# A change to a kernel

A Trainium2 kernel in raw Bass. Each change is traced through the code before it is run; then its result is given, and at the end why.

## The inputs

From the reference program:

~~~python
D_MODEL = 1024
BATCH = 1
SEQ = 2048
DEPTH = 1
D_MIX = D_MODEL
D_REC = D_MIX // 2
D_ATT = D_MIX - D_REC
N_LRU_BLOCKS = 8
LRU_BLOCK = D_REC // N_LRU_BLOCKS
LRU_C = 8.0
CONV_WIDTH = 4
HEAD_DIM = 64
N_HEADS = D_ATT // HEAD_DIM
DILATED_PATTERNS = ((128, 1), (512, 4), (2048, 16))
ROPE_THETA = 10000.0
NORM_EPS = 1e-6
NEG_INF = -1e30
D_IN_PROJ = 2 * D_REC + 4 * D_ATT
SPLIT_IDX = (D_REC, 2 * D_REC, 2 * D_REC + D_ATT, 2 * D_REC + 2 * D_ATT, 2 * D_REC + 3 * D_ATT)
DEPTH_2 = 2
GRID_W = 64
CTX_LEN = 256
BRANCH = 256
MIX_WIDTH = 4 * BRANCH
CONV_K = 3
ATT_HEADS = 4
ATT_KV_HEADS = 2
Q_BLOCK = 128
HG_HEADS = 4
HG_DK = BRANCH // HG_HEADS
HG_DV = BRANCH // HG_HEADS
HG_CHUNK = 64
FN_GROUPS = 4
FN_DIM = BRANCH // FN_GROUPS
EPS = 1e-6
IN_SPLITS = (256, 256, 256, 256,
             256, 128, 128, 256,
             256, 256, 256, 256, 256,
             256, 256)
IN_COLS = 3584
_drawn_inputs = setup_inputs
def setup_inputs(seed=0):
    out = dict(first_inputs(seed))
    for name, value in second_inputs(seed + 1).items():
        if name != "x":
            out[name + "_2"] = value
    return out
def setup_inputs(seed=0):
    import zlib
    import numpy as np
    out = dict(_drawn_inputs(seed))
    spreads = {}
    factors = {'conv_b': 3.954,
     'b_rg_a': 30.417,
     'b_rg_x': 8.0,
     'ctx_2': 8.0,
     'c_ctx_2': 8.0,
     'b_mod_2': 2.754,
     'q_norm_g_2': 8.0,
     'k_norm_g_2': 8.0,
     'hgrn_lb_2': 6.21,
     'hgrn_norm_g_2': 4.027}
    for name, (base, spread) in spreads.items():
        noise = np.random.default_rng([zlib.crc32(name.encode()), seed]).standard_normal(out[name].shape)
        drawn = base * np.exp(spread * noise) if base else spread * noise
        out[name] = __import__('jax').numpy.asarray(drawn.astype(out[name].dtype))
    for name, factor in factors.items():
        out[name] = (out[name] * factor).astype(out[name].dtype)
    return out
~~~

## The kernel

This version passes the check below. Parts that the changes do not touch are left out, as marked.

~~~python
from contextlib import ExitStack, contextmanager
import numpy as np
import concourse.bass as bass
from concourse import mybir
F32 = mybir.dt.float32
F32R = mybir.dt.float32r
I32 = mybir.dt.int32
ALU = mybir.AluOpType
ACT = mybir.ActivationFunctionType
AXX = mybir.AxisListType.X
P = 128
D = 1024
S = 2048
KT = D // P
NT = S // P
CH = 512
GC = 256
EPS = 1e-6
# ... lines 19 to 29 left out
    def at(self, n):
        return self.base + n
class Env:
    def __init__(self, nc, A):
        self.nc, self.A = nc, A
# ... lines 35 to 41 left out
    def sem(self, name):
        if name not in self.sems:
            if self.free:
                self.sems[name] = self.free.pop()
            else:
                self.made += 1
                self.sems[name] = Sem(self.stack.enter_context(self.nc.semaphore(f"{name}_{self.made}")))
        return self.sems[name]
# ... lines 50 to 52 left out
    def stage(self):
        before = set(self.sems)
        yield
        self.retire(*sorted(n for n in self.sems if n not in before and n not in LASTING))
    def sb(self, ctx, name, shape, dt=F32):
        self.n_names += 1
        return ctx.enter_context(self.nc.sbuf_tensor(f"{name}_{self.n_names}", shape, dt))
    def sb_over(self, name, shape, dt, offset):
        self.n_names += 1
        return self.nc.alloc_sbuf_tensor_at(f"{name}_{self.n_names}", shape, dt, offset=offset)
    def banks(self, ctx, name, n):
        self.n_names += 1
        return [ctx.enter_context(self.nc.psum_tensor(f"{name}{i}_{self.n_names}", [P, CH], F32)) for i in range(n)]
    def load_groups(self, eng, upto):
        for g in range(self.loaded, min(upto, len(self.groups))):
            if g >= 2:
                eng.wait_ge(self.sem("w_used").h, g - 1)
            ap, c0 = self.groups[g]
            eng.dma_start(self.wring[:, g % 2, :, :],
                          ap[:, c0:c0 + GC].rearrange("(k p) c -> p k c", p=P)).then_inc(self.sem(f"w_loaded{g % 2}").h, 16)
        self.loaded = max(self.loaded, min(upto, len(self.groups)))
# ... lines 74 to 78 left out
        self.eng, self.sem, self.n = eng, sem, 0
# ... lines 80 to 86 left out
    nc, A = env.nc, env.A
# ... lines 88 to 95 left out
    place, tile, at = {}, 0, 0
    for name, _, n in rows:
# ... lines 98 to 102 left out
    env.place = place
# ... lines 104 to 107 left out
    ld, tr, ev = env.sem("vec_loaded"), env.sem("vec_turned"), env.sem("vec_copied")
# ... lines 109 to 126 left out
        pt = env.banks(ctx, "ps_cols", 1)[0]
        ps2 = pm[3]
        block = ctx.enter_context(nc.Block())
# ... lines 130 to 160 left out
            def turn(g):
                pe.wait_ge(rc.h, 2 * g + 2)
                for m in range(4):
                    mm = pe.transpose(pt[:, 4 * g + m:4 * g + m + 1], row[0:1, g, m * P:(m + 1) * P], env.ident[0:1, 0:1])
                mm.then_inc(tn.h, 1)
# ... lines 166 to 282 left out
def stage_norm(env, hT, pieces, rows=None):
    nc = env.nc
    tiles, groups = [], []
    for src, n, col0, mod in pieces:
# ... lines 287 to 292 left out
    sq, ms, rs, xn, tb = env.sem("x_squared"), env.sem("x_mean"), env.sem("x_rstd"), env.sem("x_normed"), env.sem("x_turned")
    ev = [env.sem("turn_copied_act"), env.sem("turn_copied_dve")]
# ... lines 295 to 298 left out
        junk = env.sb(ctx, "x_junk", [P, 2, D])
        st = env.sb(ctx, "x_stat", [P, 3, len(tiles)])
        ps = [env.banks(ctx, "ps_turn_a", 2), env.banks(ctx, "ps_turn_d", 2)]
        block = ctx.enter_context(nc.Block())
        @block.sync
        def _(sp):
            for i, (src, t) in enumerate(tiles):
                if i < RX and rows is not None:
                    continue
                if i >= RX:
                    sp.wait_ge(tb.h, tb.at(8 * group_of[i - RX] + 8))
                sp.dma_start(x[:, i % RX, :], src[t * P:(t + 1) * P, :]).then_inc(xl[i % RX].h, 16)
            env.load_groups(sp, env.next_group + 2)
# ... lines 312 to 329 left out
        def _(pool):
            for i in range(len(tiles)):
                pool.wait_ge(ms.h, ms.at(i + 1))
                pool.tensor_tensor(st[:, 2, i:i + 1], st[:, 1, i:i + 1], env.mhalf[:, :], ALU.pow).then_inc(rs.h, 1)
# ... lines 334 to 342 left out
            def mean(i):
                dve.wait_ge(sq.h, sq.at(i + 1))
                dve.tensor_scalar(st[:, 1, i:i + 1], st[:, 0, i:i + 1], 1.0 / D, EPS, ALU.mult, ALU.add).then_inc(ms.h, 1)
# ... lines 346 to 358 left out
        def _(pe):
            for gi, (g0, m, col, mod) in enumerate(groups):
                pe.wait_ge(xn.h, xn.at(g0 + m))
                for k in range(KT):
                    n = 4 * gi + k // 2
                    if n >= 2:
                        pe.wait_ge(ev[k % 2].h, ev[k % 2].at(n - 1))
                    for j in range(m):
                        mm = pe.transpose(ps[k % 2][n % 2][:, j * P:(j + 1) * P],
                                          x[:, (g0 + j) % RX, k * P:(k + 1) * P], env.ident[:, :])
                    mm.then_inc(tb.h, 1)
# ... lines 370 to 372 left out
    for s_, c_ in ((sq, n), (ms, n), (rs, n), (xn, n), (tb, 8 * g), (ev[0], 4 * g), (ev[1], 4 * g)):
        s_.base += c_
def stage_recurrent(env, hT, yaT, sumsq, ya_d):
    nc, A = env.nc, env.A
# ... lines 377 to 396 left out
        block = ctx.enter_context(nc.Block())
# ... lines 398 to 498 left out
        def _(pool):
            pool.memset(wg[:, :, :, :], 0.0).then_inc(env.sem("wg_zero").h, 1)
            for c in range(CT):
                pool.wait_ge(sg.h, sg.at((2 * c + 2) * NCH))
                pool.wait_ge(cv.h, cv.at(c + 1))
                pool.tensor_tensor(ii[:, :], ii[:, :], xc[:, :], ALU.mult).then_inc(ix.h, 1)
# ... lines 505 to 539 left out
    for s_, c_ in ((xe, CT * NCH), (ge, CT * NCH), (pm_x, CT * NCH), (pm_g, CT * NCH), (cv, CT), (gm, 2 * CT * NCH),
                   (sg, 2 * CT * NCH), (ab, 2 * CT), (sd, CT), (rt, CT), (ix, CT), (yd, CT), (y2, CT), (ss, CT)):
# ... lines 542 to 551 left out
    fhs, fls, whs, wls, stp = (env.sem(n) for n in ("features_high", "features_low", "weights_high", "weights_low", "step_mm"))
    av, rd, st = env.sem("plain_out"), env.sem("rope_read"), env.sem("rope_sum")
# ... lines 554 to 564 left out
        wl = [env.sb_over("weights_low", [P, KT, CH], F32R, at + B16) for at in w_at]
# ... lines 566 to 569 left out
        pt = env.banks(ctx, "ps_qk", 4)
        block = ctx.enter_context(nc.Block())
        tiles = lambda x: [ps[2 * (x % 2) + i] for i in range(2)]
        @block.sync
        def _(sp):
            for x in range(2 * NC):
                j, q = divmod(x, NC)
                if q == 0:
                    env.load_groups(sp, g0 + 2 * j + 4)
                sp.wait_ge(av.h, av.at(2 * x + 2))
                rows = (v_d, gb_d)[j].rearrange("(t p) c -> p t c", p=P)
                sp.dma_start(rows[:, 2 * q:2 * q + 2, :], vb[j][:, x % NRO, :, :]).then_inc(dv[x % NRO].h, 16)
            env.load_groups(sp, g0 + 8)
            for i in range(NRO):
                sp.wait_ge(dv[i].h, dv[i].at(16 * (2 * NC // NRO)))
        @block.tensor
        def _(pe):
            def turn(y):
                pe.wait_ge(st.h, st.at(2 * (y + 1)))
                for h in range(2):
                    n = 2 * y + h
                    if n >= 4:
                        pe.wait_ge(tc.h, tc.at(n - 3))
                    for pr in range(2):
                        for i in range(2):
                            c = (2 * h + pr) * P
                            mm = pe.transpose(pt[n % 4][:, (2 * pr + i) * P:(2 * pr + i + 1) * P],
                                              a_[:, (2 * y + i) % NRN, c:c + P], env.ident[:, :])
                    mm.then_inc(tq.h, 1)
# ... lines 599 to 733 left out
        def _(pool):
            for r in range(4 * NC):
                pool.wait_ge(rd.h, rd.at(r + 1))
                pool.tensor_tensor(a_[:, r % NRN, :], a_[:, r % NRN, :], b_[:, r % 2, :], ALU.add).then_inc(st.h, 1)
    for s_, c_ in ((fhs, NS), (fls, NS), (whs, 16), (wls, 16), (stp, NS), (av, 4 * NC), (rd, 4 * NC), (st, 4 * NC), (tq, 4 * NC),
                   (tc, 4 * NC), (yst, 16 * CT)):
# ... lines 740 to 743 left out
def stage_dilated(env, vspace, QT, KTt, v_d, res_d, mod_d, yaT, ya_d):
# ... lines 745 to 766 left out
    ms = [env.sem("mod2_stored0"), env.sem("mod2_stored1")]
    yld = env.sem("ya_loaded")
    with ExitStack() as ctx:
        V = vspace[:, :, :].rearrange("p (b x) s -> p b (x s)", b=2).rearrange("p b (t c) -> p b t c", c=H1 * HD)
# ... lines 771 to 780 left out
        pt = env.banks(ctx, "ps_pt", 2)
        pv = env.banks(ctx, "ps_pv", 2)
        block = ctx.enter_context(nc.Block())
# ... lines 784 to 845 left out
            def turn(u):
                w = plan[u][5]
                pe.wait_ge(ex.h, ex.at(4 * (u + 1)))
                for b in range(2):
                    if u >= 1:
                        c = (tc0, tc1)[b]
                        pe.wait_ge(c.h, c.at(u))
                    for j in range(2):
                        for x in range(w):
                            mm = pe.transpose(pt[b][:, (j * w + x) * P:(j * w + x + 1) * P],
                                              pr[:, u % 2, 2 * b + j, x * P:(x + 1) * P], env.ident[:, :])
                    mm.then_inc(tm.h, 1)
# ... lines 858 to 966 left out
    for s_, c_ in (*((ml[i], 16 * len(range(i, MH, NM))) for i in range(NM)), (mu, MH), (mk, U), (cw, 1), (yld, 16 * CT), (ms[0], 16 * MH), (ms[1], 16 * MH),
                   (smm, U), (sm_, 4 * U), (ex, 4 * U), (tm, 2 * U), (tc0, U), (tc1, U), (pvm, U), (pvc, U),
                   (vl[0], 32), (vl[1], 16), (rs[0], 16 * (U // 4)), (rs[1], 16 * (U // 4))):
        s_.base += c_
def stage_output1(env, yaT, sumsq, res_d, gb_d, gate, h_d, gate_d, mod_d):
    nc, A = env.nc, env.A
# ... lines 973 to 978 left out
    wl = [env.sem(f"wo_loaded{i}") for i in range(4)]
    whs, wls, rai, ra = env.sem("wo_high"), env.sem("wo_low"), env.sem("ra_mean"), env.sem("ra_ready")
    mn, wx, rm, ad, yb = (env.sem(n) for n in ("min_ready", "weight_exp", "rows_weighted", "rows_added", "yb_done"))
    yah, yal, tm, tch, tcl = (env.sem(n) for n in ("ya_high", "ya_low", "yb_turned", "yb_high", "yb_low"))
    sqy, iny, pwy, sqm, inm, pwm = (env.sem(n) for n in ("yb_sq", "yb_mean", "yb_rstd", "mix_sq", "mix_mean", "mix_rstd"))
    mma, mmb, pa, pb, st = (env.sem(n) for n in ("out_a", "out_b", "out_a_scaled", "out_b_added", "out_sum"))
# ... lines 985 to 987 left out
        whi = env.sb(ctx, "w_out_high", [P, KT, D], F32R)
        wlo = env.sb(ctx, "w_out_low", [P, KT, D], F32R)
# ... lines 990 to 995 left out
        junk = env.sb(ctx, "junk", [P, o + D])
# ... lines 997 to 1011 left out
        block = ctx.enter_context(nc.Block())
# ... lines 1013 to 1076 left out
            def turn(t):
                pe.wait_ge(yb.h, yb.at(t + 1))
                if t >= 1:
                    pe.wait_ge(tcl.h, tcl.at(t))
                for j in range(4):
                    mm = pe.transpose(pT[:, j * P:(j + 1) * P], ybn[:, t % 2, j * P:(j + 1) * P], env.ident[:, :])
                mm.then_inc(tm.h, 1)
# ... lines 1084 to 1243 left out
    for s_, c_ in (*((x, 32) for x in wl), (whs, KT), (wls, KT), (rai, 1), (ra, 1), (mn, NT), (wx, NT), (rm, NT), (ad, 2 * NT),
                   (yb, NT), (yah, NT), (yal, NT), (tm, NT), (tch, NT), (tcl, NT), (sqy, NT), (iny, NT), (pwy, NT), (sqm, NT),
                   (inm, NT), (pwm, NT), (mma, NT), (mmb, NT), (pa, 2 * NT), (pb, 2 * NT), (st, NT), (mu, 1), (md, 32), (gcs, 2),
                   (gtn, 1), (gdn, 64), *((hs[i], 16 * len(range(i, NT, NX))) for i in range(NX)),
                   *((ld[i], 64 * len(range(i, NT, NB))) for i in range(NB)),
                   *((xld[i], 16 * len(range(i, NT, NB))) for i in range(NB))):
        s_.base += c_
CTX = 256
W = S + CTX
# ... lines 1253 to 1257 left out
        self.env, self.hT, self.jobs, self.g0 = env, hT, jobs, env.next_group
# ... lines 1259 to 1262 left out
        self.wl = env.sb(ctx, "weights_low", [P, KT, GC], F32R)
        self.ps = env.banks(ctx, "ps_proj", 8)
        names = ("features_high", "features_low", "weights_high", "weights_low", "step_mm")
        self.fhs, self.fls, self.whs, self.wls, self.stp = (env.sem(n) for n in names)
# ... lines 1267 to 1277 left out
        env, KS, NB = self.env, self.KS, self.NB
# ... lines 1279 to 1301 left out
        env, KS, NB = self.env, self.KS, self.NB
# ... lines 1303 to 1328 left out
        env, KS, NB = self.env, self.KS, self.NB
# ... lines 1330 to 1362 left out
        for s_, c_ in ((self.fhs, n), (self.fls, n), (self.whs, 2 * g), (self.wls, 2 * g), (self.stp, n)):
            s_.base += c_
        for e, s_ in self.out.items():
# ... lines 1366 to 1371 left out
        block = ctx.enter_context(nc.Block())
# ... lines 1373 to 1381 left out
        def _(sp):
            env.load_groups(sp, proj.g0 + 3 + 1)
        @block.tensor
        def _(pe):
            proj.tensor(pe)
        @block.scalar
        def _(act):
            proj.scalar(act, take)
        @block.vector
        def _(dve):
            proj.vector(dve, None)
# ... lines 1393 to 1395 left out
def stage_hgrn_scan(env, layer, d, hT, qT, vN, oT, out_ctx):
    nc, A = env.nc, env.A
# ... lines 1398 to 1402 left out
    PH, SKEW, RS = 11, 5, 8
# ... lines 1404 to 1409 left out
    with ExitStack() as ctx:
# ... lines 1411 to 1416 left out
        st = env.sb(ctx, "state", [P, 2, RS, HD])
# ... lines 1418 to 1423 left out
        block = ctx.enter_context(nc.Block())
# ... lines 1425 to 1434 left out
        def _(sp):
            env.load_groups(sp, g + 1 + 1)
# ... lines 1437 to 1471 left out
            def turn(s, pr):
                n = steps[s][1]
                pe.wait_ge(up[pr].h, up[pr].at(ups(s + 1)))
                if s + 1 < NSTEP:
                    pe.wait_ge(sg[pr].h, sg[pr].at(2 * s + 4))
                for i in range(n):
                    mm = pe.transpose(pf[pr][:, i * P:(i + 1) * P], kb[:, s % 2, pr, i * P:(i + 1) * P], env.ident[:, :])
                mm.then_inc(tm[pr].h, 1)
# ... lines 1480 to 1595 left out
        def _(dve):
# ... lines 1597 to 1613 left out
            def keep(s, pr, ph):
# ... lines 1615 to 1618 left out
                for h in range(2):
# ... lines 1620 to 1622 left out
                    ins = dve.copy_predicated(dst, mask, src)
                ins.then_inc(cp[pr].h, 1)
            for pr, s, ph in slots():
                col, n = steps[s]
# ... lines 1627 to 1669 left out
        for s_, c_ in ((pj, NSTEP), (sg, 2 * NSTEP), (fl, 2 * NSTEP if layer == 1 else 0), (pd, 7 * NSTEP), (sc, 8 * (NSTEP - off)),
                       (up, ups(NSTEP)), (cp, 6 * (NSTEP - off)), (ca, 2 * (NSTEP - off)), (tm, NSTEP), (tc, NSTEP),
                       (um, NSTEP), (su, WT), (om, NSTEP - off), (oc, NSTEP - off), (qs, NSTEP - off)):
# ... lines 1673 to 1675 left out
def stage_hgrn_norm(env, layer, oT, zT, chunks):
    nc = env.nc
    units = [(pr, c) for pr in range(2) for c in chunks]
    sq, mm_, rt, rc, sd, yo = (env.sem(n) for n in ("o_squared", "o_mean", "o_root", "o_recip", "o_scaled", "o_gated"))
    with ExitStack() as ctx:
# ... lines 1681 to 1683 left out
        block = ctx.enter_context(nc.Block())
        gains = env.cols("hgrn_norm_g_2", 4)
        @block.scalar
        def _(act):
            for u in range(len(units) + 1):
                if u < len(units):
# ... lines 1690 to 1692 left out
                    act.activation(o2[:, u % 2, 0:n], oT[:, pr, c0:c0 + n], ACT.Square).then_inc(sq.h, 1)
                if u >= 1:
# ... lines 1695 to 1699 left out
                    act.activation(rr[:, v % 2, 0:n], ps[v % 2][:, 0:n], ACT.Sqrt, bias=env.eps[:, :]).then_inc(rt.h, 1)
        @block.tensor
        def _(pe):
            for u, (pr, (c0, n)) in enumerate(units):
                pe.wait_ge(sq.h, sq.at(u + 1))
                if u >= 2:
                    pe.wait_ge(rt.h, rt.at(u - 1))
                pe.matmul(ps[u % 2][:, 0:n], env.headmean[:, :], o2[:, u % 2, 0:n], start=True, stop=True).then_inc(mm_.h, 1)
        @block.vector
        def _(dve):
            for u, (pr, (c0, n)) in enumerate(units):
                o = oT[:, pr, c0:c0 + n]
                dve.wait_ge(rt.h, rt.at(u + 1))
                dve.reciprocal(rr[:, u % 2, 0:n], rr[:, u % 2, 0:n]).then_inc(rc.h, 1)
                dve.wait_ge(rc.h, rc.at(u + 1))
                dve.scalar_tensor_tensor(out=o, in0=o, scalar=gains[:, 2 * layer + pr:2 * layer + pr + 1],
                                         in1=rr[:, u % 2, 0:n], op0=ALU.mult, op1=ALU.mult).then_inc(sd.h, 1)
        @block.gpsimd
        def _(pool):
            for u, (pr, (c0, n)) in enumerate(units):
                o = oT[:, pr, c0:c0 + n]
                pool.wait_ge(sd.h, sd.at(u + 1))
                pool.tensor_tensor(o, o, zT[:, pr, c0:c0 + n], ALU.mult).then_inc(yo.h, 1)
    for s_ in (sq, mm_, rt, rc, sd, yo):
        s_.base += len(units)
def stage_qkv2(env, layer, hT, q_d, room, spare, KA, KB, VN, qtiles):
    nc, A = env.nc, env.A
# ... lines 1727 to 1729 left out
    NQ, NK = 3, 4
    mmd, nrm, rp, st = env.sem("proj_mm"), env.sem("qk_normed"), env.sem("rope_read"), env.sem("rope_sum")
    sq, mn, pw, vv = env.sem("qk_sq"), env.sem("qk_mean"), env.sem("qk_rstd"), env.sem("v_kept")
    tq, kh, kl = env.sem("k_turned"), env.sem("k_high"), env.sem("k_low")
    qs = [env.sem(f"q_stored{i}") for i in range(NQ)]
    with ExitStack() as ctx:
# ... lines 1736 to 1739 left out
        take, at = {}, 0
# ... lines 1741 to 1744 left out
        nn, ta, tb, qn, nat = ring("nn", 2), ring("ta", 2), ring("tb", 2), ring("qn", NQ), ring("nat", NK)
        cs = spare[:, 0:64 * NT].rearrange("p (i t e) -> p i t e", i=2, t=NT)
        ps = env.banks(ctx, "ps_proj", 4)
        pt = env.banks(ctx, "ps_k", NK)
        block = ctx.enter_context(nc.Block())
        ld = env.sem("axial_loaded")
        @block.sync
        def _(sp):
            sp.dma_start(cs[:, :, :, :], A["k_axial"]).then_inc(ld.h, 16)
            sp.dma_start(gn[:, 0, :], A["q_norm_g_2"][layer:layer + 1, :].to_broadcast([P, HD])).then_inc(ld.h, 16)
            sp.dma_start(gn[:, 1, :], A["k_norm_g_2"][layer:layer + 1, :].to_broadcast([P, HD])).then_inc(ld.h, 16)
            env.load_groups(sp, g0 + 2)
            for t in range(qtiles):
                sp.wait_ge(st.h, st.at(t + 1))
                sp.dma_start(q_d[t * P:(t + 1) * P, :], qn[:, t % NQ, :]).then_inc(qs[t % NQ].h, 16)
            env.load_groups(sp, g0 + 2 + 1)
            for i in range(NQ):
                sp.wait_ge(qs[i].h, qs[i].at(16 * len(range(i, qtiles, NQ))))
        @block.tensor
        def _(pe):
            def turn(u):
                g, t, nh = units[u]
                if g == 0:
                    return
                pe.wait_ge(st.h, st.at(u + 1))
                if t >= NK:
                    pe.wait_ge(kl.h, kl.at(t - NK + 1))
                for kv in range(2):
                    mm = pe.transpose(pt[t % NK][:, kv * P:(kv + 1) * P], nat[:, t % NK, kv * P:(kv + 1) * P], env.ident[:, :])
                mm.then_inc(tq.h, 1)
            for u, (g, t, nh) in enumerate(units):
                w = env.group_here(pe, g0 + g)
                if u >= 4:
                    pe.wait_ge(nrm.h, nrm.at(u - 3))
                    pe.wait_ge(sq.h, sq.at(u - 3))
# ... lines 1780 to 1784 left out
                mm.then_inc(mmd.h, 1)
                if u + 1 == NU or units[u + 1][0] != g:
                    pe.wait_ge(mmd.h, mmd.at(u + 1))
# ... lines 1788 to 1793 left out
        def _(act):
            def high(u):
# ... lines 1796 to 1806 left out
                act.activation(KA[HD:P, 1, ts], pt[t % NK][HD:P, P:2 * P], ACT.Copy).then_inc(kh.h, 1)
# ... lines 1808 to 1810 left out
            for u, (g, t, nh) in enumerate(units):
                act.wait_ge(mmd.h, mmd.at(u + 1))
                if u >= 2:
                    act.wait_ge(mn.h, mn.at(u - 1))
                act.activation(s2[:, u % 2, 0:nh * HD], ps[u % 4][:, 0:nh * HD], ACT.Square).then_inc(sq.h, 1)
# ... lines 1816 to 1822 left out
        def _(dve):
            link = Link(dve, env.sem("dve_chain"))
            dve.wait_ge(ld.h, ld.at(48))
            def mean(u):
                nh = units[u][2]
                dve.wait_ge(sq.h, sq.at(u + 1))
                link(dve.tensor_reduce(ss[:, 0, u, 0:nh], s2[:, u % 2, 0:nh * HD].rearrange("p (h e) -> p h e", e=HD),
                                       AXX, ALU.add))
                dve.tensor_scalar(ss[:, 1, u, 0:nh], ss[:, 0, u, 0:nh], 1.0 / HD, EPS, ALU.mult, ALU.add).then_inc(mn.h, 1)
# ... lines 1832 to 1841 left out
            for u, (g, t, nh) in enumerate(units):
# ... lines 1843 to 1847 left out
                dve.wait_ge(pw.h, pw.at(u + 1))
                if u >= 2:
                    dve.wait_ge(st.h, st.at(u - 1))
# ... lines 1851 to 1855 left out
                if t >= NT:
                    dve.tensor_tensor(v3(ta), v3(nn), gn[:, g, None, :].to_broadcast([P, nh, HD]), ALU.mult)
                    dve.memset(tb[:, u % 2, 0:w], 0.0).then_inc(rp.h, 1)
                else:
# ... lines 1860 to 1865 left out
                    dve.tensor_tensor(v4(tb)[:, :, :, 1], v4(nn)[:, :, :, 0], sinv, ALU.mult).then_inc(rp.h, 1)
# ... lines 1867 to 1872 left out
        def _(pool):
            def add(u):
# ... lines 1875 to 1881 left out
                dst = (qn[:, t % NQ, :] if g == 0 else nat[:, t % NK, :]).rearrange("p (h x e) -> p h x e", x=2, e=HD)
                twice = lambda a: a[:, u % 2, 0:w].rearrange("p (h e) -> p h e", e=HD)[:, :, None, :].to_broadcast([P, nh, 2, HD])
                pool.tensor_tensor(dst, twice(ta), twice(tb), ALU.add).then_inc(st.h, 1)
            for u, (g, t, nh) in enumerate(units):
                pool.wait_ge(mn.h, mn.at(u + 1))
                pool.tensor_tensor(ss[:, 2, u, 0:nh], ss[:, 1, u, 0:nh], env.mhalf[:, :].to_broadcast([P, nh]), ALU.pow)\
                    .then_inc(pw.h, 1)
# ... lines 1889 to 1891 left out
    for s_, c_ in ((mmd, NU), (nrm, NU), (rp, NU), (st, NU), (sq, NU), (mn, NU), (pw, NU), (vv, WT), (tq, WT), (kh, 2 * WT),
                   (kl, WT), (ld, 48), *((qs[i], 16 * len(range(i, qtiles, NQ))) for i in range(NQ))):
        s_.base += c_
    env.next_group += 2
def stage_attend(env, hT, q_d, room, KA, KB, VN, aT, spare, with_ctx, zchunks):
# ... lines 1897 to 1930 left out
    with ExitStack() as ctx:
# ... lines 1932 to 1953 left out
        def _(sp):
            for n in range(2 * G):
                if n >= 1:
                    sp.wait_ge(qt.h, qt.at(n))
                tile = groups[n // 2][0] // P + n % 2
                sp.dma_start(qd[:, :], q_d[tile * P:(tile + 1) * P, :]).then_inc(ql.h, 16)
                if n == 0:
                    env.load_groups(sp, g0 + 1 + 1)
# ... lines 1962 to 2084 left out
        def _(act):
# ... lines 2086 to 2111 left out
            for s, (g, j) in enumerate(slots):
# ... lines 2113 to 2116 left out
                act.activation(pT[s % 3], sT[s % 2][:, :, :], ACT.Exp, scale=HD ** -0.5).then_inc(ex.h, 1)
# ... lines 2118 to 2146 left out
        def _(dve):
# ... lines 2148 to 2152 left out
            def maxima(g, x):
                t, i, c, key, n = parts[g][x]
                dve.wait_ge(mxm.h, mxm.at(chunk0[g] + x + 1))
                if i is None:
                    ins = dve.tensor_reduce(part[:, g % 2, t, c, :].rearrange("p (v i) -> p v i", v=2),
                                            pM[:, :, 0:2 * n].rearrange("p v (i c) -> p v i c", i=2), AXX, ALU.max)
                else:
                    ins = dve.tensor_reduce(part[:, g % 2, t, c, :].rearrange("p (v i) -> p v i", v=2)[:, :, i],
                                            pM[:, :, 0:n], AXX, ALU.max)
                ins.then_inc(mxr.h, 1)
# ... lines 2163 to 2168 left out
            def finish(g, x):
                cs = slice(x * P, (x + 1) * P)
                dve.wait_ge(dn.h, dn.at(g + 1))
                ins = dve.reciprocal(px[:, cs], px[:, cs])
                if x == 3:
                    ins.then_inc(rc.h, 1)
# ... lines 2175 to 2204 left out
def stage_fourier(env, hT, uT, yT, with_ctx, zt_d):
# ... lines 2206 to 2209 left out
    mmd, ev = env.sem("proj_mm"), env.sem("proj_out")
# ... lines 2211 to 2219 left out
    with ExitStack() as ctx:
# ... lines 2221 to 2257 left out
        def _(pe):
            def project(u):
                g, m, (c0, n), dst = units[u]
                w = env.group_here(pe, g0 + g)
                if u >= 2:
                    pe.wait_ge(ev.h, ev.at(u - 1))
# ... lines 2264 to 2266 left out
                mm.then_inc(mmd.h, 1)
                if u + 1 == len(units) or units[u + 1][0] != g:
                    pe.wait_ge(mmd.h, mmd.at(u + 1))
# ... lines 2270 to 2292 left out
            pe.wait_ge(ev.h, ev.at(half))
# ... lines 2294 to 2329 left out
        def _(act):
            def project_out(u):
                g, m, (c0, n), dst = units[u]
                act.wait_ge(mmd.h, mmd.at(u + 1))
                out, src = dst[:, m, c0:c0 + n], ps[u % 2][:, 0:n]
                if g == 0 and c0 < S:
                    out = dst[:, m, 0:S].rearrange("p (b t a) -> p t b a", b=NB, a=8)[:, c0 // P:(c0 + n) // P]
                    src = src.rearrange("p (t b a) -> p t b a", b=NB, a=8)
                act.activation(out, src, ACT.Copy if g == 0 else ACT.Silu).then_inc(ev.h, 1)
# ... lines 2339 to 2364 left out
        def _(dve):
# ... lines 2366 to 2370 left out
            dve.wait_ge(ev.h, ev.at(len(units)))
# ... lines 2372 to 2376 left out
            if with_ctx:
# ... lines 2378 to 2381 left out
                for m in range(2):
                    dve.tensor_tensor(yT[:, m, S:W], yT[:, m, S:W], pc[m][:, 0:CTX], ALU.mult).then_inc(c_ev.h, 1)
# ... lines 2384 to 2394 left out
def stage_conv(env, layer, hT, yT, with_ctx):
# ... lines 2396 to 2400 left out
    with ExitStack() as ctx:
# ... lines 2402 to 2408 left out
        def _(sp):
            env.load_groups(sp, proj.g0 + 4)
        @block.tensor
        def _(pe):
            proj.tensor(pe)
        @block.scalar
        def _(act):
            def take(act, g, chunk, banks):
                c0, n = chunk
                x = chunks.index(chunk)
                if g == 3 and x >= 1:
                    act.wait_ge(gt.h, gt.at(x))
                for m, bank in enumerate(banks):
                    if g == 0:
                        ins = act.activation(yT[:, m, c0:c0 + n], bank[:, 0:n], ACT.Copy)
                    else:
                        ins = act.activation(zb[:, m, 0:n], bank[:, 0:n], ACT.Silu)
                return ins
            proj.scalar(act, take)
        @block.gpsimd
        def _(pool):
            for x, (c0, n) in enumerate(chunks):
                pool.wait_ge(act_out.h, act_out.at(N + x + 1))
                pool.wait_ge(dve_out.h, dve_out.at(N + x + 1))
                y = yT[:, :, c0:c0 + n]
                pool.tensor_tensor(y, y, zb[:, :, 0:n], ALU.mult).then_inc(gt.h, 1)
        @block.vector
        def _(dve):
            link = Link(dve, env.sem("dve_chain"))
            def take(dve, g, chunk, banks):
# ... lines 2439 to 2441 left out
                for m, bank in enumerate(banks):
                    y = yT[:, m, c0:c0 + n]
                    ins = dve.tensor_tensor(y, y if g == 1 else tmp[:, m, 0:n], bank[:, 0:n], ALU.mult)
                return ins
            def taps(g, x, k0):
# ... lines 2447 to 2450 left out
                if x == 0 and k0 == 0:
                    dve.wait_ge(dve_out.h, dve_out.at(N))
                    for j in range(1, N):
                        c = chunks[j][0]
                        ins = dve.tensor_copy(edge[:, :, j:j + 1], yT[:, :, c - 1:c])
                    link(ins)
# ... lines 2457 to 2459 left out
                y, t = yT[:, m, :], tmp[:, m, :]
# ... lines 2461 to 2466 left out
                                                  op0=ALU.mult, op1=ALU.add))
                r = n if c0 + n not in (S, W) else n - 1
                link(dve.scalar_tensor_tensor(out=t[:, 0:r], in0=y[:, c0 + 1:c0 + 1 + r], scalar=wc(2), in1=t[:, 0:r],
                                              op0=ALU.mult, op1=ALU.add))
            proj.vector(dve, take, taps)
# ... lines 2472 to 2500 stand in the diff
            for k in range(KT):
                if k >= 4:
                    sp.wait_ge(wls.h, wls.at(k - 3))
                if k in (2, 3):
                    for v in range(2):
                        r = 2 * P + v * P + (k - 2) * HD
# ... lines 2507 to 2513 stand in the diff
            for i in range(NTI + 1):
                if i < NTI:
# ... lines 2516 to 2531 stand in the diff
                pe.wait_ge(yls.h, yls.at(i + 1))
                for half in range(2):
                    sl = slice(half * CH, (half + 1) * CH)
                    for k in range(KT):
                        if i == 0 and half == 0:
                            pe.wait_ge(wls.h, wls.at(k + 1))
                        for n, (y, w) in enumerate(((yh, whi), (yh, wlo), (yl, whi))):
# ... lines 2539 to 2544 stand in the diff
            def low(i):
                col = tiles[i][3]
                dve.wait_ge(yhs.h, yhs.at(i + 1))
                if i >= 2:
# ... lines 2549 to 2554 stand in the diff
                if k == 0:
                    low(0)
            dve.wait_ge(gl.h, gl.at(16 * (len(pieces) + (1 if final else 0))))
# ... lines 2558 to 2563 stand in the diff
                for half in range(2):
                    sl = slice(half * CH, (half + 1) * CH)
                    ins = dve.tensor_tensor(t_[:, sl], ps[i % 2][half][:, :], g_[:, gi, sl], ALU.mult)
                ins.then_inc(gd.h, 1)
# ... lines 2568 to 2579 stand in the diff
            def high(i):
                col = tiles[i][3]
# ... lines 2582 to 2587 stand in the diff
                act.activation(whi[:, k, :], raw[:, k % 4, :], ACT.Copy).then_inc(whs.h, 1)
# ... lines 2589 to 2608 stand in the diff
        xl[i].base += n
        hs[i].base += n
def stage_gqa(env, layer, hT, q_d, room, spare, VN, aT, qtiles, with_ctx, zchunks):
    with ExitStack() as ctx:
        KA = env.sb(ctx, "k_split", [P, 2, W], F32R)
        KB = env.sb(ctx, "k_high_ones", [P, 2, W], F32R)
        with env.stage():
            stage_qkv2(env, layer, hT, q_d, room, spare, KA, KB, VN, qtiles)
        with env.stage():
            stage_attend(env, hT, q_d, room, KA, KB, VN, aT, spare, with_ctx, zchunks)
def program(nc, A, upto=99, layers=(0, 1), skip1=False):
    env = Env(nc, A)
    env.next_group = 0
    with env.stack:
        top = env.stack
        env.cols = lambda key, n: env.vcols[:, env.place[key][0], env.place[key][1]:env.place[key][1] + n]
        env.ident = env.sb(top, "ident", [P, P])
        env.vcols = env.sb(top, "vcols", [P, 2, P])
        env.ones = env.sb(top, "ones", [P, P])
# ... lines 2628 to 2641 left out
        gate_d = [[nc.dram_tensor(f"gate{l}{v}", [1, D], F32, kind="Internal").ap() for v in range(2)] for l in range(2)]
# ... lines 2643 to 2646 left out
        with ExitStack() as one:
# ... lines 2648 to 2655 left out
            with ExitStack() as pr:
                hT = env.sb(pr, "h_t", [P, KT, S])
                with ExitStack() as tables:
# ... lines 2659 to 2667 left out
                    stage_norm(env, hT, [(A["x"][0], NT, 0, (m[:, 0, 0, :], m[:, 0, 1, :]))], x_rows)
                    first.close()
                    stage_recurrent(env, hT, yaT, sumsq, ya_d)
                    with ExitStack() as qk:
                        env.q_at = nc.sbuf_base
                        QT = env.sb(qk, "q_t", [P, 4, S])
                        KTt = env.sb(qk, "k_t", [P, 4, S])
                        stage_qkvg(env, hT, QT, KTt, v_d, gb_d)
                        stage_dilated(env, hT, QT, KTt, v_d, res_d, mod_d, yaT, ya_d)
            with env.stage():
                stage_output1(env, yaT, sumsq, res_d, gb_d, gate, h_d, gate_d, mod_d)
        if upto == 1:
            return
        env.retire("mod2_w0", "mod2_w1", "mod2_w2", "mod2_used", "mod2_kept", "mod2_vectors", "mod2_stored0", "mod2_stored1", "xa_out", "ga_out", "conv_done", "gate_mm", "gate_act", "xa_mm", "ga_mm", "decay_done", "decay_sq",
                   "root_done", "gated_in", "score_mm", "score_min", "prob_exp", "prob_turned",
                   "prob_copied_act", "prob_copied_dve", "pv_mm", "pv_copied")
        zt_d = nc.dram_tensor("t2_rows", [P, 16, 2 * GC], F32, kind="Internal").ap()
        q_d = nc.dram_tensor("q_rows", [W, 4 * P], F32, kind="Internal").ap()
# ... lines 2686 to 2707 stand in the diff
                    with env.stage():
                        stage_hgrn_scan(env, l, d, hT, yT[:, 0:2, :], vN, yT[:, 4:6, :], with_ctx)
                with env.stage():
                    stage_hgrn_norm(env, l, yT[:, 4:6, :], yT[:, 6:8, :], chunks)
                stage_gqa(env, l, hT, q_d, yT[:, 0:2, :].rearrange("p a s -> p (a s)"), yT[:, 6, :],
                          yT[:, 7, :].rearrange("p (t c) -> p t c", c=P), yT[:, 2:4, :], qtiles, with_ctx, chunks)
                with env.stage():
                    stage_fourier(env, hT, yT[:, 0:2, :], yT[:, 6:8, :], with_ctx, zt_d)
# ... lines 2716 to 2726 stand in the diff
    mask1 = np.zeros((P, 2 * P), np.float32)
    mask1[:, :P][i[None, :] < i[:, None]] = BIG
    mask1[:, P:][i[None, :] > i[:, None]] = BIG
    invf = (np.float32(10000.0) ** (-np.arange(32, dtype=np.float32) / np.float32(32))).astype(np.float32)[None]
    lev = np.zeros((P, 2, 6, P // 2), np.float32)
# ... lines 2732 to 2746 left out
    two = lambda m: np.kron(np.eye(2), m)
# ... lines 2748 to 2755 left out
    scale = 1 / np.sqrt(S * HD)
# ... lines 2757 to 2783 left out
~~~

## The check

Each version is built for the chip and then run in the instruction-level simulator with its race detector on. The run must end, and the outputs must be finite and agree with the reference within bounds. A version can fail by a data race, a semaphore race, a deadlock, NaN or inf, wrong values, a read of memory that it has not written, or a refusal by the build. The simulator fills memory that was never written with NaN and refuses most reads of bytes that still belong to an earlier tile.

## Change 1, to the kernel above

~~~diff
--- before.py
+++ after.py
@@ -2472,29 +2472,38 @@
             link.close()
     gt.base += N
     proj.close()
-def stage_output2(env, yT, w_ap, pieces, final):
+def stage_output2(env, yT, w_ap, pieces, final, at=None):
     nc, A = env.nc, env.A
-    tiles = [(src, dst, t, col0 + t * P, gi) for gi, (src, dst, n, col0, _) in enumerate(pieces) for t in range(n)]
+    tiles = [(src, dst, t, col0 + t * P, gi) for gi, (src, dst, n, col0, *_) in enumerate(pieces) for t in range(n)]
     NTI = len(tiles)
     wl, gl = [env.sem(f"wo_loaded{i}") for i in range(4)], env.sem("gate_loaded")
     xl = [env.sem(f"o2_x{i}") for i in range(2)]
     hs = [env.sem(f"o2_stored{i}") for i in range(2)]
     mmd, gd, ad, sq, ms, pw, fn = (env.sem(n) for n in ("out_mm", "out_gated", "out_added", "fin_sq", "fin_mean", "fin_rstd", "fin_done"))
     last = fn if final else ad
+    xns, tb = env.sem("h_normed"), env.sem("h_turned")
+    ev = [env.sem("turn_copied_act"), env.sem("turn_copied_dve")]
     whs, wls, yhs, yls = (env.sem(n) for n in ("w_high", "w_low", "y_high", "y_low"))
     with ExitStack() as ctx:
         g_ = env.sb(ctx, "gates", [P, len(pieces), D])
         x = env.sb(ctx, "x_res", [P, 2, D])
         t_ = env.sb(ctx, "gated", [P, D])
-        junk = env.sb(ctx, "junk", [P, D]) if final else None
+        junk = env.sb(ctx, "junk", [P, D])
+        xn = None if final else env.sb(ctx, "h_normed", [P, 2, D])
         fg = env.sb(ctx, "final_gain", [P, D]) if final else None
-        yh = env.sb(ctx, "y_high", [P, 2, KT, P], F32R)
         yl = env.sb(ctx, "y_low", [P, 2, KT, P], F32R)
-        whi = env.sb(ctx, "w_out_high", [P, KT, D], F32R)
-        wlo = env.sb(ctx, "w_out_low", [P, KT, D], F32R)
+        if at is None:
+            yh = env.sb(ctx, "y_high", [P, 2, KT, P], F32R)
+            whi = env.sb(ctx, "w_out_high", [P, KT, D], F32R)
+            wlo = env.sb(ctx, "w_out_low", [P, KT, D], F32R)
+        else:
+            yh = env.sb_over("y_high", [P, 2, KT, P], F32R, at)
+            whi = env.sb_over("w_out_high", [P, KT, D], F32R, at + 8 * D)
+            wlo = env.sb_over("w_out_low", [P, KT, D], F32R, at + 40 * D)
         raw = env.wring.rearrange("p a k c -> p (a k c)").rearrange("p (s c) -> p s c", s=4)
         st = env.sb(ctx, "fin_stat", [P, 3, NTI])
         ps = [env.banks(ctx, f"ps_o{i}", 2) for i in range(2)]
+        pt = None if final else [env.banks(ctx, f"ps_turn{i}", 2) for i in range(2)]
         block = ctx.enter_context(nc.Block())
         @block.sync
         def _(sp):
@@ -2507,7 +2516,7 @@
                         sp.dma_start(raw[HD * v:HD * (v + 1), k % 4, :], w_ap[r:r + HD, :]).then_inc(wl[k % 4].h, 16)
                 else:
                     sp.dma_start(raw[:, k % 4, :], w_ap[k * P:(k + 1) * P, :]).then_inc(wl[k % 4].h, 16)
-            for i, (_, _, _, _, gd_) in enumerate(pieces):
+            for i, (_, _, _, _, gd_, _) in enumerate(pieces):
                 sp.dma_start(g_[:, i, :], gd_.to_broadcast([P, D])).then_inc(gl.h, 16)
             if final:
                 sp.dma_start(fg[:, :], A["final_g_2"].rearrange("(a d) -> a d", a=1).to_broadcast([P, D])).then_inc(gl.h, 16)
@@ -2516,16 +2525,31 @@
                     src, dst, t, col, gi = tiles[i]
                     if i >= 2:
                         sp.wait_ge(hs[i % 2].h, hs[i % 2].at(16 * (i // 2)))
+                        if not final:
+                            sp.wait_ge(xns.h, xns.at(i - 1))
                     sp.dma_start(x[:, i % 2, :], src[t * P:(t + 1) * P, :]).then_inc(xl[i % 2].h, 16)
                 if i >= 1:
                     v = i - 1
                     src, dst, t, col, gi = tiles[v]
                     sp.wait_ge(last.h, last.at(v + 1))
                     sp.dma_start(dst[t * P:(t + 1) * P, :], x[:, v % 2, :]).then_inc(hs[v % 2].h, 16)
+                    if v == 1 and not final:
+                        sp.wait_ge(wls.h, wls.at(KT))
+                        env.load_groups(sp, env.next_group + 2)
             for i in range(2):
                 sp.wait_ge(hs[i].h, hs[i].at(16 * len(range(i, NTI, 2))))
         @block.tensor
         def _(pe):
+            def turn(v):
+                pe.wait_ge(xns.h, xns.at(v + 1))
+                if v >= 2:
+                    for e in ev:
+                        pe.wait_ge(e.h, e.at(v - 1))
+                for half in range(2):
+                    for j in range(4):
+                        k = 4 * half + j
+                        mm = pe.transpose(pt[v % 2][half][:, j * P:(j + 1) * P], xn[:, v % 2, k * P:(k + 1) * P], env.ident[:, :])
+                    mm.then_inc(tb.h, 1)
             for i, (src, dst, t, col, gi) in enumerate(tiles):
                 if i >= 2:
                     pe.wait_ge(gd.h, gd.at(i - 1))
@@ -2539,6 +2563,11 @@
                             mm = pe.matmul(ps[i % 2][half][:, :], y[:, i % 2, k, :], w[:, k, sl],
                                            start=(k == 0 and n == 0), stop=(k == KT - 1 and n == 2))
                 mm.then_inc(mmd.h, 1)
+                if not final and i >= 2:
+                    turn(i - 2)
+            if not final:
+                for v in range(NTI - 2, NTI):
+                    turn(v)
         @block.vector
         def _(dve):
             link = Link(dve, env.sem("dve_chain"))
@@ -2549,6 +2578,22 @@
                     dve.wait_ge(mmd.h, mmd.at(i - 1))
                 dve.tensor_tensor(yl[:, i % 2, :, :], yT[:, :, col:col + P], yh[:, i % 2, :, :].bitcast(F32), ALU.subtract)\
                    .then_inc(yls.h, 1)
+            def mean(v):
+                dve.wait_ge(sq.h, sq.at(v + 1))
+                dve.tensor_scalar(st[:, 1, v:v + 1], st[:, 0, v:v + 1], 1.0 / D, EPS, ALU.mult, ALU.add).then_inc(ms.h, 1)
+            def normed(v):
+                dve.wait_ge(pw.h, pw.at(v + 1))
+                if v >= 2:
+                    dve.wait_ge(tb.h, tb.at(2 * (v - 1)))
+                dve.tensor_scalar(xn[:, v % 2, :], x[:, v % 2, :], st[:, 2, v:v + 1], None, ALU.mult).then_inc(xns.h, 1)
+            def turned(v):
+                mod, col = pieces[tiles[v][4]][5], tiles[v][3]
+                dve.wait_ge(tb.h, tb.at(2 * v + 2))
+                for j in range(4):
+                    k = 4 + j
+                    ins = dve.tensor_scalar(yT[:, k, col:col + P], pt[v % 2][1][:, j * P:(j + 1) * P], mod[0][:, k:k + 1],
+                                            mod[1][:, k:k + 1], ALU.mult, ALU.add)
+                ins.then_inc(ev[1].h, 1)
             for k in range(KT):
                 dve.wait_ge(whs.h, whs.at(k + 1))
                 dve.tensor_tensor(wlo[:, k, :], raw[:, k % 4, :], whi[:, k, :].bitcast(F32), ALU.subtract).then_inc(wls.h, 1)
@@ -2558,6 +2603,8 @@
             for i, (src, dst, t, col, gi) in enumerate(tiles):
                 if i + 1 < NTI:
                     low(i + 1)
+                if not final and i >= 1:
+                    mean(i - 1)
                 dve.wait_ge(mmd.h, mmd.at(i + 1))
                 if i >= 1:
                     dve.wait_ge(ad.h, ad.at(i))
@@ -2568,12 +2615,21 @@
                 dve.wait_ge(gd.h, gd.at(i + 1))
                 dve.wait_ge(xl[i % 2].h, xl[i % 2].at(16 * (i // 2 + 1)))
                 dve.tensor_tensor(x[:, i % 2, :], x[:, i % 2, :], t_[:, :], ALU.add).then_inc(ad.h, 1)
+                if not final and i >= 1:
+                    normed(i - 1)
+                if not final and i >= 2:
+                    turned(i - 2)
                 if final:
                     dve.wait_ge(sq.h, sq.at(i + 1))
                     dve.tensor_scalar(st[:, 1, i:i + 1], st[:, 0, i:i + 1], 1.0 / D, EPS, ALU.mult, ALU.add).then_inc(ms.h, 1)
                     dve.wait_ge(pw.h, pw.at(i + 1))
                     dve.scalar_tensor_tensor(out=x[:, i % 2, :], in0=x[:, i % 2, :], scalar=st[:, 2, i:i + 1], in1=fg[:, :],
                                              op0=ALU.mult, op1=ALU.mult).then_inc(fn.h, 1)
+            if not final:
+                mean(NTI - 1)
+                normed(NTI - 1)
+                for v in range(NTI - 2, NTI):
+                    turned(v)
             link.close()
         @block.scalar
         def _(act):
@@ -2582,6 +2638,13 @@
                 if i >= 2:
                     act.wait_ge(mmd.h, mmd.at(i - 1))
                 act.activation(yh[:, i % 2, :, :], yT[:, :, col:col + P], ACT.Copy).then_inc(yhs.h, 1)
+            def turned(v):
+                mod, col = pieces[tiles[v][4]][5], tiles[v][3]
+                act.wait_ge(tb.h, tb.at(2 * v + 1))
+                for k in range(4):
+                    ins = act.activation(yT[:, k, col:col + P], pt[v % 2][0][:, k * P:(k + 1) * P], ACT.Identity,
+                                         bias=mod[1][:, k:k + 1], scale=mod[0][:, k:k + 1])
+                ins.then_inc(ev[0].h, 1)
             high(0)
             for k in range(KT):
                 act.wait_ge(wl[k % 4].h, wl[k % 4].at(16 * (k // 4 + 1 + (k % 4 in (2, 3)))))
@@ -2589,20 +2652,23 @@
             for i in range(NTI):
                 if i + 1 < NTI:
                     high(i + 1)
-                if final:
-                    act.wait_ge(ad.h, ad.at(i + 1))
-                    if i >= 1:
-                        act.wait_ge(sq.h, sq.at(i))
-                    act.activation(junk[:, :], x[:, i % 2, :], ACT.Square, accum_out=st[:, 0, i:i + 1]).then_inc(sq.h, 1)
-        if final:
-            @block.gpsimd
-            def _(pool):
-                for i in range(NTI):
-                    pool.wait_ge(ms.h, ms.at(i + 1))
-                    pool.tensor_tensor(st[:, 2, i:i + 1], st[:, 1, i:i + 1], env.mhalf[:, :], ALU.pow).then_inc(pw.h, 1)
-    f = NTI if final else 0
-    for s_, c_ in (*((x, 48 if i in (2, 3) else 32) for i, x in enumerate(wl)), (whs, KT), (wls, KT), (yhs, NTI), (yls, NTI), (gl, 16 * (len(pieces) + (1 if final else 0))), (mmd, NTI), (gd, NTI), (ad, NTI), (sq, f), (ms, f),
-                   (pw, f), (fn, f)):
+                act.wait_ge(ad.h, ad.at(i + 1))
+                if i >= 1:
+                    act.wait_ge(sq.h, sq.at(i))
+                act.activation(junk[:, :], x[:, i % 2, :], ACT.Square, accum_out=st[:, 0, i:i + 1]).then_inc(sq.h, 1)
+                if not final and i >= 2:
+                    turned(i - 2)
+            if not final:
+                for v in range(NTI - 2, NTI):
+                    turned(v)
+        @block.gpsimd
+        def _(pool):
+            for i in range(NTI):
+                pool.wait_ge(ms.h, ms.at(i + 1))
+                pool.tensor_tensor(st[:, 2, i:i + 1], st[:, 1, i:i + 1], env.mhalf[:, :], ALU.pow).then_inc(pw.h, 1)
+    f, r = (NTI, 0) if final else (0, NTI)
+    for s_, c_ in (*((x, 48 if i in (2, 3) else 32) for i, x in enumerate(wl)), (whs, KT), (wls, KT), (yhs, NTI), (yls, NTI), (gl, 16 * (len(pieces) + (1 if final else 0))), (mmd, NTI), (gd, NTI), (ad, NTI), (sq, NTI), (ms, NTI),
+                   (pw, NTI), (fn, f), (xns, r), (tb, 2 * r), (ev[0], r), (ev[1], r)):
         s_.base += c_
     for i in range(2):
         n = 16 * len(range(i, NTI, 2))
@@ -2686,22 +2752,29 @@
         h1_d = nc.dram_tensor("h1_rows", [S, D], F32, kind="Internal").ap()
         c1_d = nc.dram_tensor("c1_rows", [CTX, D], F32, kind="Internal").ap()
         rows = [(h_d, A["ctx_2"][0]), (h1_d, c1_d)]
+        two_at = nc.sbuf_base
+        two = env.sb(top, "features_or_outputs", [P, KT, W])
         for l in layers:
             tag = f"l{l}"
             h_in, c_in = rows[l]
             with ExitStack() as lay:
-                env.y_at = nc.sbuf_base
-                yT = env.sb(lay, "y_t", [P, KT, W])
                 feat = ExitStack()
-                hT = env.sb(feat, "h_t", [P, KT, W])
+                if l == layers[0]:
+                    env.y_at, yT = two_at, two
+                    hT = env.sb(feat, "h_t", [P, KT, W])
+                else:
+                    hT = two
+                    env.y_at = nc.sbuf_base
+                    yT = env.sb(lay, "y_t", [P, KT, W])
                 m = env.mods[tag]
                 with_ctx = l == 0
                 chunks = CHUNKS if with_ctx else CHUNKS[:-1]
                 qtiles = WT if with_ctx else NT
                 vN = yT[:, 2:4, :].rearrange("p a (t c) -> p (a t) c", c=GC)
-                with env.stage():
-                    stage_norm(env, hT, [(h_in, NT, 0, (m[:, 0, 0, :], m[:, 0, 1, :])),
-                                         (c_in, CTX // P, S, (m[:, 1, 0, :], m[:, 1, 1, :]))])
+                if l == layers[0]:
+                    with env.stage():
+                        stage_norm(env, hT, [(h_in, NT, 0, (m[:, 0, 0, :], m[:, 0, 1, :])),
+                                             (c_in, CTX // P, S, (m[:, 1, 0, :], m[:, 1, 1, :]))])
                 with env.stage():
                     stage_hgrn_in(env, hT, yT[:, 0:2, :], vN, yT[:, 6:8, :], chunks)
                 for d in range(2):
@@ -2716,11 +2789,12 @@
                 with env.stage():
                     stage_conv(env, l, hT, yT[:, 0:2, :], with_ctx)
                 feat.close()
-                pieces = [(h_in, A["out"] if l == 1 else h1_d, NT, 0, gate_d[l][0])]
+                n = env.mods[f"l{min(l + 1, 1)}"]
+                pieces = [(h_in, A["out"] if l == 1 else h1_d, NT, 0, gate_d[l][0], (n[:, 0, 0, :], n[:, 0, 1, :]))]
                 if with_ctx:
-                    pieces.append((c_in, c1_d, CTX // P, S, gate_d[l][1]))
+                    pieces.append((c_in, c1_d, CTX // P, S, gate_d[l][1], (n[:, 1, 0, :], n[:, 1, 1, :])))
                 with env.stage():
-                    stage_output2(env, yT, A["w_out_2"][l], pieces, final=l == 1)
+                    stage_output2(env, yT, A["w_out_2"][l], pieces, final=l == 1, at=two_at if l == 1 else None)
 def constants():
     i = np.arange(P)
     ident = np.eye(P, dtype=np.float32)
~~~

### Trace

1. The diff, hunk by hunk.
 - Signature and setup of `stage_output2`: adds `at`; pieces get a sixth element; new semaphores `xns`, `tb`, `ev`; `junk` always; `xn` ring of 2; `yh`, `whi`, `wlo` optionally placed over `at`; four banks `pt`.
 - sync: extra wait on `xns` before a load of `x`; group prefetch into `wring` at v == 1.
 - tensor: `turn(v)` transposes `xn` into `pt`, two tiles behind.
 - vector: `mean`, `normed`, `turned` (rows 4..7 of `yT`).
 - scalar: Square for every tile, `turned` (rows 0..3 of `yT`).
 - gpsimd: the pow block always exists; bases adjusted.
 - `program`: `two` at the top; layer 0 uses it as `yT`, layer 1 as `hT`; `stage_norm` only in layer 0; pieces carry the mods of layer 1.

2. Overlay bytes. `two` is [P, 8, 2304] fp32 = 73728 bytes. `yh` is 2·8·128·4 = 8192 from `at`; `whi` is 8·1024·4 = 32768 from `at + 8 * D` = 8192, ending at 40960; `wlo` starts at `at + 40 * D` = 40960 and ends at 73728. The fit is exact. In layer 1 these bytes are `hT`, whose readers sit in earlier stages, and `stage_output2` reads only `yT`, which lies elsewhere. `yh`, `whi`, `wlo` are all written (by `high` and the weight split) before the first matmul reads them.

3. Space in layer 0's output stage: `two` 73728, gates 8192, x 8192, t_ 4096, junk 4096, xn 8192, yl 8192, yh 8192, whi and wlo 65536, st 3·18·4 = 216. Sum 188632. Visible top tensors: ident 512, vcols 1024, ones 512, and wring 16384 (2·8·256·4): 18432. Total 207064. The Trainium skill's SBUF page gives about 208 KiB usable, so about 5,800 bytes remain for head mean, mods, eps, mhalf and other lasting tensors, whose allocations are in the left-out lines. A head-mean matrix is 512 and mods a few hundred bytes, so an overflow is not shown; the margin is a residual risk. Layer 1: 147456 + 4096 + 8192 + 4·3072 + 8192 is far smaller.

4. PSUM: `ps` 4 banks and `pt` 4 banks, 8 in all. `ps_proj` elsewhere takes 8 banks in a stage, so none is held at the top. The final variant allocates no `pt`. For layer 0, ACT reads only `pt[.][0]` and DVE only `pt[.][1]`, while PE writes the pair `v % 2` after `e.at(v - 1)` on both, meaning `turned(v-2)` done by both. The other pair may be read meanwhile, in other banks. Closed.

5. Does `turned(v)` overwrite `yT` columns still needed? Its columns are `col..col+128` of tile v. They are read by `high(v)` and `low(v)`. The chain is `yhs` and `yls` of v → matmul v → `mmd` → gate → `ad` → Square → `ms` → `pw` → `xns` → `turn(v)` → `tb` → `turned(v)`. All reads of those columns have finished; `high(i+1)` and `low(i+1)` touch other columns.

6. Ring `x`. At sp i = 2: `hs[0]` ≥ 16 (store of tile 0 landed) and `xns` ≥ 1. `normed(0)` follows `pw` 1, which follows the Square of tile 0, so all three readers are done. Middle, i = 9: `xns.at(8)` covers `normed(7)`, same slot 1. Can this wait deadlock? `normed(7)` stands on DVE after the add of tile 8, whose load sp issued at i = 8. It closes. Last load i = 17 needs `normed(15)`, after the add of tile 16, loaded at i = 16.

7. Ring `xn`. `normed(v)` waits `tb.at(2 * (v - 1))`: turns 0..v-2 done, two increments each. v = 2 waits for 2, i.e. `turn(0)`, slot 0. On DVE `normed(2)` is in trip 3; PE issues `turn(0)` after matmul 2, which needs `yls` 3 from trip 1 and `gd` 1. No cycle.

8. DVE trips by hand. Trip 0: low(1), add 0. Trip 1: low(2), `mean(0)` waits `sq` 1 (ACT after `ad` 1), add 1, `normed(0)`. Trip 2: low(3) needs `yhs` 4, from ACT's `high(3)` in its trip 2, after its trip 1 which needed only `ad` 2. Then mean(1), add 2, normed(1), `turned(0)` with `tb` 2. PE after matmul 2 runs `turn(0)`, `xns` 1 present. ACT trip 2: high(3), waits `ad` 3, Square, `turned(0)`. Trip 3 on DVE needs `high(4)`, behind ACT's `turned(0)`, which PE has already enabled. No cycle appears.
 Tail, NTI = 18: PE in trip 17 does `turn(15)`, then 16 and 17. DVE: `turned(15)`, `mean(17)` (`sq` 18 precedes ACT's `turned(15)`), `normed(17)` waiting `tb` 32 = turns 0..15, then `turned(16)`, `turned(17)`. `turn(17)` waits `ev` 16, that is `turned(15)`, earlier on both engines. Closed.

9. Same-engine hazards. The Trainium skill says a DVE read after write needs a semaphore. `mean` output goes to gpsimd and returns through `pw`; `normed` reads `x` from the add of the previous trip, and `pw` v+1 implies `ad` v+1 through Square. ACT's `junk` rewrite keeps `sq.at(i)`. `st` columns are ordered by `sq`, `ms`, `pw`.

10. Prefetch into `wring`. `raw` aliases it: 4 slots of 1024. `wls.at(KT)` comes after the DVE's last `raw` read, each after `whs`, so ACT's reads are done too, and the `raw` DMA writes were awaited via `wl`. sp reaches it at v = 1 with all weight DMAs issued. Groups g ≥ 2 wait `w_used`, already met by the conv stage. Layer 1 previously got this same `next_group + 2` prefetch in `stage_norm`, so removing that call leaves no group unloaded.

11. Is all of layer 1's `hT` written? Layer 0 has with_ctx true: 16 tiles at 0..2047 and 2 at S..W, rows 0..3 by ACT and 4..7 by DVE: complete. The mods are `env.mods["l1"]`, index 0 for x and 1 for context, as the old call used. No mod load stands in the layer loop, so they exist beforehand. `h1_d` is still stored, and sp drains `hs`, so layer 1's residual read is safe.

12. Bases: `sq`, `ms`, `pw` now NTI; `xns` r, `tb` 2r, `ev` r each, zero when final, matching the increments. Unpacking: `*_` and a sixth `_` fit the six-tuples.

13. Operands: DVE `turned` has one PSUM input with SBUF scalars; ACT reads PSUM with pointer bias and scale; gpsimd touches only SBUF. A layer 1 `feat` with nothing pushed closes harmlessly. `env.y_at` follows `yT` in both layers, so overlays relative to it stay inside; users in left-out lines cannot be checked.

14. Weighing: no ordering fault, cycle or missing write was found. The riskiest new access is `turned` writing over `yT` in place, closed by `dve.wait_ge(tb.h, tb.at(2 * v + 2))` and ACT's wait for `2 * v + 1`, which stand behind matmul v. The remaining doubt is the SBUF total of step 3. The forecast is a pass.

Verdict before the run: it passes the check (chance of passing: 82 in 100).

### Result

The version passed the check. It also gave the right result on a Trainium2 chip.

## Why change 1 passed

A near version read memory that it had not written, or went out of bounds:

~~~text
RuntimeError: Attempt to read data for sbuf tensor h_t_197 (id: 155) accessed memory that's potentially conflicting with
  - y_t_110 (line 59, 
~~~

From that version to this one:

~~~diff
--- before.py
+++ after.py
@@ -2753,4 +2753,6 @@
         c1_d = nc.dram_tensor("c1_rows", [CTX, D], F32, kind="Internal").ap()
         rows = [(h_d, A["ctx_2"][0]), (h1_d, c1_d)]
+        two_at = nc.sbuf_base
+        two = env.sb(top, "features_or_outputs", [P, KT, W])
         for l in layers:
             tag = f"l{l}"
@@ -2758,11 +2760,9 @@
             with ExitStack() as lay:
                 feat = ExitStack()
-                h_at = nc.sbuf_base
                 if l == layers[0]:
-                    env.y_at = h_at
-                    yT = env.sb(lay, "y_t", [P, KT, W])
+                    env.y_at, yT = two_at, two
                     hT = env.sb(feat, "h_t", [P, KT, W])
                 else:
-                    hT = env.sb(lay, "h_t", [P, KT, W])
+                    hT = two
                     env.y_at = nc.sbuf_base
                     yT = env.sb(lay, "y_t", [P, KT, W])
@@ -2795,5 +2795,5 @@
                     pieces.append((c_in, c1_d, CTX // P, S, gate_d[l][1], (n[:, 1, 0, :], n[:, 1, 1, :])))
                 with env.stage():
-                    stage_output2(env, yT, A["w_out_2"][l], pieces, final=l == 1, at=h_at if l == 1 else None)
+                    stage_output2(env, yT, A["w_out_2"][l], pieces, final=l == 1, at=two_at if l == 1 else None)
 def constants():
     i = np.arange(P)
~~~

The easiest place to break is layer 1's input. In the layer loop `stage_norm` now runs only for `l == layers[0]`, so layer 1's `hT` holds only what layer 0's `stage_output2` stored through `yT[:, k, col:col + P]`: k 0 to 3 on ScalarE, 4 to 7 on VectorE, 18 tiles, all 2304 columns.

The checker follows tensors, not just bytes. The near version allocated `y_t` in layer 0 and a separate `h_t` in layer 1. Its message says a read of `h_t_197` touched memory conflicting with `y_t_110`: bytes filled under one name and read under another. The message names no instruction; the first reader is likely the projection in `stage_hgrn_in`.

Here `two = env.sb(top, "features_or_outputs", [P, KT, W])` is one tensor, living in `top` across both layers. Layer 0 takes it by `env.y_at, yT = two_at, two` and layer 1 by `hT = two`, so writer and reader share one tensor. The deciding rule is the stated check and this message. Whether the near version's bytes would be right on a chip was not run.

The later reuse is legal because `yh`, `whi` and `wlo`, placed over `two_at`, are written under their own names before any matmul reads them. The in-place writes to `yT` stand behind `tb`, which follows matmul v.

The trace in hindsight. The forecast was right. Step 11 came nearest: it shows that 18 tiles fill every column and row of layer 1's `hT`. It never tested that writer and reader are the same tensor, the point the near version fails on; step 1 only records that `two` serves both. Step 5 soundly closes the in-place overwrite.

Step 3 is false where it says layer 1 "is far smaller": 147456 + 4096 + 8192 + 12288 + 8192 + 192 for `fin_stat` is 180416, only 8216 bytes below layer 0's 188632. Its other sums recount correctly. The pass settles its doubt about the space. Step 10's "already met by the conv stage" and step 13's overlays relative to `env.y_at` rested on left-out lines.

To carry over. When one stage's output becomes the next stage's input in the same bytes, check that writer and reader use the same tensor, since this checker refuses most reads, through a second tensor placed over the address, of bytes filled under the first one's name. Then check that every column and row is written.
